# A change to a kernel

A Trainium2 kernel in raw Bass. Each change is traced through the code before it is run; then its result is given, and at the end why.

## The inputs

From the reference program:

~~~python
D_MODEL = 2048
BATCH = 1
SEQ = 256
DEPTH = 2
GRID_W = 64
CTX_LEN = 256
D_MLSTM = D_MODEL // 2
N_MLSTM_HEADS = 4
MLSTM_HEAD_DIM = D_MLSTM // N_MLSTM_HEADS
MLSTM_CHUNK = 64
QK_CONV = 3
N_DIR = 2
D_POOL = D_MODEL - D_MLSTM
POOL_WINDOWS = (2, 4, 8, 16)
N_POOL_GROUPS = len(POOL_WINDOWS)
POOL_GROUP_DIM = D_POOL // N_POOL_GROUPS
N_GATE = 2 * N_DIR * N_MLSTM_HEADS
N_IN_EVEN = 5 * D_MLSTM + N_GATE + 2 * D_POOL
EVEN_SPLITS = (D_MLSTM, 2 * D_MLSTM, 3 * D_MLSTM, 4 * D_MLSTM, 5 * D_MLSTM,
               5 * D_MLSTM + N_GATE, 5 * D_MLSTM + N_GATE + D_POOL)
D_SGU = D_MODEL
N_SGU_HEADS = 8
SGU_HEAD_DIM = D_SGU // N_SGU_HEADS
SGU_CHUNK = 128
N_IN_ODD = 3 * D_SGU
N_EVEN = (DEPTH + 1) // 2
N_ODD = DEPTH // 2
DEEPNORM_ALPHA = (2.0 * DEPTH) ** 0.25
DEEPNORM_BETA = (8.0 * DEPTH) ** -0.25
LN_EPS = 1e-5
DEPTH_2 = 1
PLE_DIM = 256
RMS_EPS = 1e-6
N_HEADS = 16
QK_NOPE_DIM = 128
QK_ROPE_DIM = 64
V_HEAD_DIM = 128
QK_HEAD_DIM = QK_NOPE_DIM + QK_ROPE_DIM
def setup_inputs(seed=0):
    out = dict(first_inputs(seed))
    for name, value in second_inputs(seed + 1).items():
        if name != "x":
            out[name + "_2"] = value
    return out
def setup_inputs(seed=0):
    import zlib
    import numpy as np
    out = dict(_drawn_inputs(seed))
    spreads = {}
    factors = {'ctx': 2.855,
     'conv_qk': 2.719,
     'b_igate': 64.0,
     'mh_norm_g': 5.963,
     'pool_scale': 4.221,
     'sgu_ln_g': 4.774,
     'sgu_ln_b': 7.933,
     'b_sp': 3.501,
     'b_gate_2': 8.0,
     'q_norm_2': 4.816,
     'kv_norm_2': 3.941,
     'b_rg_a_2': 64.0,
     'b_rg_x_2': 64.0,
     'ple_norm_2': 26.025,
     'conv_b_2': 5.63,
     'ffn_norm_2': 2.923}
    for name, (base, spread) in spreads.items():
        noise = np.random.default_rng([zlib.crc32(name.encode()), seed]).standard_normal(out[name].shape)
        drawn = base * np.exp(spread * noise) if base else spread * noise
        out[name] = __import__('jax').numpy.asarray(drawn.astype(out[name].dtype))
    for name, factor in factors.items():
        out[name] = (out[name] * factor).astype(out[name].dtype)
    return out
~~~

## The kernel

This version passes the check below. Parts that the changes do not touch are left out, as marked.

~~~python
from contextlib import ExitStack
import numpy as np
import concourse.bass as bass
from concourse import mybir
F32 = mybir.dt.float32
F32R = mybir.dt.float32r
U32 = mybir.dt.uint32
F16 = mybir.dt.float16
ALU = mybir.AluOpType
ACT = mybir.ActivationFunctionType
AX = mybir.AxisListType.X
P = 128
T = 256
# ... lines 14 to 20 left out
NH = 4
ALPHA = 4.0 ** 0.25
LN_EPS = 1e-5
RMS_EPS = 1e-6
ROW = 64
PAD = 8
ROWP = ROW + 2 * PAD
# ... lines 28 to 32 left out
GR = 4
NG = KC // GR
# ... lines 35 to 104 left out
    for name, pattern, iters, tiles, eng in STAGES:
        s = Stage()
        s.name, s.pattern, s.iters, s.tiles, s.eng = name, pattern, iters, tiles, eng
# ... lines 108 to 130 left out
def program(nc, A, out):
    with ExitStack() as ctx:
# ... lines 133 to 147 left out
        cond = fixed("cond", [P, KC, 2], F32)
        mrow = fixed("mrow", [64, T], F32)
        erow = fixed("erow", [64, T], F32)
        acol = fixed("acol", [P, 2, 4, 4], F32)
# ... lines 152 to 156 left out
        def zone(name, kb, shape, dt=F32):
            off = z0 + int(kb * KB)
            assert off + int(np.prod(shape[1:])) * 4 <= nc.sbuf_usable_end, (name, off)
            return place(name, shape, dt, off)
        bank = [ctx.enter_context(nc.psum_tensor(f"bank{i}", [P, 512], F32)) for i in range(8)]
        sems = {}
        def S(name):
            if name not in sems:
                sems[name] = ctx.enter_context(nc.semaphore(name))
            return sems[name]
# ... lines 167 to 175 left out
        ident, ones = C("ident"), C("ones")
        def bc(ap, n):
            return ap.unsqueeze(1).to_broadcast([ap.shape[0], n, ap.shape[1]])
        def flat(ap):
            return ap.rearrange("p a b -> p (a b)")
        xl = [zone("xl_hi", 0, [P, KC, T], F32R), zone("xl_lo", 16, [P, KC, T], F32R)]
        xc = [zone("xc_hi", 32, [P, KC, T], F32R), zone("xc_lo", 48, [P, KC, T], F32R)]
# ... lines 183 to 190 stand in the diff
        gt = zone("gate_t", 102, [64, 512])
        gw = zone("gate_w", 104, [64, 512])
        gp = zone("gate_p", 106, [64, 512])
        gq = zone("gate_q", 108, [64, 512])
        sigo = zone("sig_o", 32, [P, 8, T])
# ... lines 196 to 208 stand in the diff
        hsq = zone("h_square", 117.25, [P, T])
        arow = zone("ada_rows", 114, [4, 2, 512])
        ch = zone("cond_parts", 110, [P, KC, 4], F32R)
# ... lines 212 to 285 left out
        def _(sp):
            sp.dma_start(cond[:], A["cond"]).then_inc(S("cond_in"), 16)
# ... lines 288 to 319 left out
            sp.wait_ge(S("out_done"), 16 * NG)
# ... lines 321 to 333 left out
        def _(pool):
# ... lines 335 to 343 left out
            for s in ORDER[1:]:
                if s.npi:
                    def body(it, last):
                        for j in range(s.npi):
# ... lines 348 to 351 left out
                            for f in range(2):
                                b = (2 * (s.n0 + j) + f) % NBUF
                                pool.wait_ge(hi_done, 2 * n + f + 1)
                                pool.tensor_tensor(lb[b][:], ring[slot][:, f * HALF:(f + 1) * HALF],
                                                   hb[b][:].bitcast(F32), ALU.subtract).then_inc(lo_done, 1)
# ... lines 357 to 364 left out
        def _(pe):
            def moving_ready(name, g):
# ... lines 367 to 370 left out
                else:
                    pe.wait_ge(S(done + "_dve"), uses * (NG - n) + g - n + 1)
            def n_unit(s, movs, per_tile, it, j):
                n_tiles = s.tiles // len(movs)
                n = s.n0 + j + it * s.npi
                for f in range(2):
                    b = (2 * (s.n0 + j) + f) % NBUF
                    pe.wait_ge(lo_done, 2 * n + f + 1)
                    for i in range(8 * f, min(8 * f + 8, n_tiles * per_tile)):
# ... lines 380 to 383 left out
                        if k == 0:
                            pe.wait_ge(tile_free[s.eng], s.base + tile[-1] + 1 + it * (s.npi * s.tiles))
# ... lines 386 to 421 left out
            def feature_sum(src, dst, ready, value, done):
                n = src.shape[1]
                for k in range(n):
                    if k % GR == 0 and (k == 0 or n == KC):
                        pe.wait_ge(S(ready), value + k // GR)
                    mm = pe.matmul(dst, ones, src[:, k, :], start=(k == 0), stop=(k == n - 1))
                mm.then_inc(S(done), 1)
            def acc_sum(dst, value, done):
                pe.wait_ge(S("h_acc"), value)
                pe.matmul(dst, ones, hacc[:], start=True, stop=True).then_inc(S(done), 1)
# ... lines 432 to 446 left out
            def ada_turn(g):
                pe.wait_ge(S("ada_rows"), 2 * g + 2)
                if g:
                    pe.wait_ge(S("mod_ready"), g)
                for b in range(2):
                    for c in range(GR):
                        mm = pe.matmul(bank[6][:, 4 * (b * GR + c):4 * (b * GR + c) + 4],
                                       arow[:, b, c * P:(c + 1) * P], ident[0:4, 0:4],
                                       start=True, stop=True, skip_group_check=True)
                mm.then_inc(S("ada_cols"), 1)
            def both_sets(dst, w, b, i, mvs, k, first, last):
                for w_, x in ((w[0], 0), (w[0], 1), (w[1], 0)):
                    for m, mv in enumerate(mvs):
                        mm = pe.matmul(dst[:, m * T:(m + 1) * T], w_[b][:, (i % 8) * P:(i % 8 + 1) * P], mv[x][:, k, :],
                                       start=(first and w_ is w[0] and x == 0 and m == 0), stop=(last and w_ is w[1]),
                                       skip_group_check=True)
# ... lines 463 to 465 left out
            for n, (kind, g, i) in enumerate(FIRST):
                for gt_ in range(NG):
# ... lines 468 to 488 left out
            def v_transposes(i):
# ... lines 490 to 493 left out
                pe.wait_ge(S("v_tok"), i + 1)
                for t in range(4):
                    mm = pe.transpose(bank[6][:, t * P:(t + 1) * P],
                                      vst[:, i % 4, 1 - t // 2, (t % 2) * P:(t % 2 + 1) * P], ident)
                mm.then_inc(S("vt_done"), 1)
            v_transposes(0)
# ... lines 500 to 520 stand in the diff
            pe.wait_ge(tile_free["D"], TILES + PLAN["poolw"].td)
            for g in range(4):
                for j in range(2):
                    for k in range(2):
                        i = (g * 2 + k) * 2 + j
                        mv = upad[:, 2 * g + k, :].rearrange("p (r c) -> p r c", r=4)[:, :, PAD:PAD + ROW]
# ... lines 527 to 541 stand in the diff
                for t in range(4):
                    for c in range(2):
                        mm = pe.matmul(bank[5 + t // 2][:, (t % 2) * T:(t % 2 + 1) * T],
                                       kk[:, 2 * hd + c, t * P:(t + 1) * P], qq[:, 2 * hd + c, :],
                                       start=(c == 0), stop=(c == 1), skip_group_check=True)
                mm.then_inc(S("scores_done"), 1)
            def prob_value(i):
                hd, d = i // 2, i % 2
# ... lines 550 to 587 stand in the diff
            run("v1", [xl])
            acc_sum(bank[5][:, 0:T], 2, "lnv_sum")
            feature_sum(sq1, bank[6][:, 0:T], "lnv_in", 1, "lnv_sum")
            run("u1", [xl], mid=(1, lambda: ada_sum(4)))
            pe.wait_ge(S("v1_norm"), NG)
            for g in range(8):
                if g >= 2:
                    pe.wait_ge(S("v1_tok"), g - 1)
                for i in range(4):
                    j = 4 * g + i
                    mm = pe.transpose(bank[5 + g % 2][:, i * P:(i + 1) * P], vf[:, j % 16, (j // 16) * P:(j // 16 + 1) * P],
                                      ident)
# ... lines 600 to 606 stand in the diff
                    pe.wait_ge(S("sgu_read"), c - 3)
                for t in range(2):
                    mm = pe.matmul(b[:, t * P:(t + 1) * P], vt1[:, t, c * P:(c + 1) * P],
                                   w[:, (c // 2) * P:(c // 2 + 1) * P], start=True, stop=True, skip_group_check=True)
# ... lines 611 to 632 left out
            for g in range(8):
                if g >= 2:
                    pe.wait_ge(S("v2_tok"), g - 1)
                for i in range(4):
                    j = 4 * g + i
                    mm = pe.transpose(bank[5 + g % 2][:, i * P:(i + 1) * P], v2f[:, j % 16, (j // 16) * P:(j // 16 + 1) * P], ident)
# ... lines 639 to 667 left out
            def att_values(hd):
# ... lines 669 to 673 left out
                pe.matmul(bank[5 + hd % 2][:, P:T], vt2[:, 1, hd * P:(hd + 1) * P], ptt[hd % 2][:, T:T + P],
                          start=False, stop=True, skip_group_check=True).then_inc(S("att_o"), 1)
# ... lines 676 to 688 left out
            for c in range(KC):
# ... lines 690 to 692 left out
                ma = pe.matmul(b[:, 0:T], wa[:, c * P:(c + 1) * P], xcv[:, c, :], start=True, stop=True,
                               skip_group_check=True)
                mx_ = pe.matmul(b[:, T:2 * T], wx[:, c * P:(c + 1) * P], xcv[:, c, :], start=True, stop=True,
                                skip_group_check=True)
# ... lines 697 to 771 left out
        def _(act):
            def hi(n, place):
                slot, loads, n_static = place
                act.wait_ge(slot_loaded[slot], 16 * loads)
                for f in range(2):
                    b = (2 * n_static + f) % NBUF
                    act.wait_ge(half_done, 2 * n + f + 1)
                    act.activation(hb[b][:], ring[slot][:, f * HALF:(f + 1) * HALF], ACT.Copy).then_inc(hi_done, 1)
# ... lines 780 to 792 left out
            def by_group(dst, src, func, ready, before, done):
                for g in range(NG):
                    act.wait_ge(S(ready), before + g + 1)
                    act.activation(flat(dst[:, g * GR:(g + 1) * GR, :]), flat(src[:, g * GR:(g + 1) * GR, :]), func
                                   ).then_inc(S(done), 1)
            roots = [0]
            def root(ap):
                roots[0] += 1
                act.preload_act_table(ACT.Sqrt)
                act.wait_ge(S("var_ready"), roots[0])
                act.activation(ap, ap, ACT.Sqrt).then_inc(S("root_done"), 1)
            def run(name, evac=None, first=(), mid=None, table=None):
                s = PLAN[name]
                if table is not None:
                    act.preload_act_table(table)
# ... lines 808 to 820 left out
                return t[:, bass.ds(i, 1), :].rearrange("p a t -> p (a t)")
# ... lines 822 to 828 stand in the diff
                act.activation(arow[:, b, :], bank[4 + b][0:4, :], ACT.Copy).then_inc(S("ada_rows"), 1)
            def x_hi(g):
                for m, (pair, src) in enumerate(((xl, tl_), (xc, tc_))):
                    act.wait_ge(S("xm_tmp"), 2 * g + m + 1)
                    act.activation(flat(pair[0][:, g * GR:(g + 1) * GR, :]), flat(src[:, g * GR:(g + 1) * GR, :]), ACT.Copy
                                   ).then_inc(S("xm_hi"), 1)
            for n in range(NFIRST + 1):
                for g in range(NG):
# ... lines 837 to 851 left out
            run("gates")
# ... lines 853 to 859 stand in the diff
                    act.wait_ge(S("h1_ready"), 1)
                act.activation(flat(h[:]), flat(h[:]), ACT.Copy, scale=ALPHA).then_inc(S(f"ax{i}"), 1)
# ... lines 862 to 878 stand in the diff
                    act.activation(flat(hq[:]), flat(hs[:, 2 * g:2 * g + 2, :]), ACT.Square
                                   ).then_inc(S("hn_sq"), 1)
                if i >= 4 and i % 2 == 0:
                    root(hr[:, (i - 4) // 2, :])
            by_group(xl[0], y0, ACT.Copy, "y0", 0, "y0_hi")
# ... lines 884 to 886 left out
            by_group(xl[0], tx, ACT.Copy, "xm1_tmp", 0, "xm1_hi")
# ... lines 888 to 890 left out
            run("u1", lambda i, ps: act.activation(at_chunk(uu, i), ps, ACT.Copy))
            run("z1", lambda i, ps: act.activation(at_chunk(zz, i), ps, ACT.Silu), table=ACT.Silu)
            by_group(yh[0], uu, ACT.Copy, "y1", 0, "y1_hi")
# ... lines 894 to 896 left out
            def rms(i):
                if i in (1, 3):
                    by_group(rq, h, ACT.Square, "h_ready", (i // 2) * NG, "rms_in")
                root(rstd[:])
                if i < 4:
                    by_group(xl[0], rt, ACT.Copy, "rms_t", (i - 1) * NG, "n2_hi")
            rms(1)
            act.dma_start(con2[:], A["con2"]).then_inc(S("con2_in"), 16)
            def c_square(i, a, b, dst):
                act.wait_ge(S("c_evac"), i)
                act.activation(flat(csq[:, dst:dst + b - a, :]), flat(cr[:, a:b, :]), ACT.Square).then_inc(S("csq"), 1)
            def c_hi(i, a, b, dst):
                act.wait_ge(S("c_norm"), i)
                act.activation(flat(cn[0][:, dst:dst + b - a, :]), flat(cr[:, a:b, :]), ACT.Copy).then_inc(S("cn_hi"), 1)
# ... lines 911 to 918 left out
            def o_hi(hd):
                act.wait_ge(S("att_o"), hd + 1)
                act.activation(oh[0][:, hd, :], bank[5 + hd % 2][:, 0:T], ACT.Copy).then_inc(S("o_hi"), 1)
            for hd in range(HEADS):
                act.wait_ge(S("att_max"), hd + 1)
                for t, a, n in ((1, 0, T), (0, T, P)):
                    act.activation(sm[hd % 2][:, a:a + n], sm[hd % 2][:, a:a + n], ACT.Exp,
                                   bias=mx[:, 2 * (hd % 4) + t:2 * (hd % 4) + t + 1],
# ... lines 927 to 934 left out
            act.activation(lam_s[:], lam_s[:], ACT.Exp, scale=-1.0).then_inc(S("lam_exp"), 1)
            for c in range(KC):
# ... lines 937 to 941 left out
                act.activation(xr[:, c, :], b[:, 0:T], ACT.Sigmoid, bias=V("b_ra", c)).then_inc(S("rg_r"), 1)
                if c >= 2:
                    act.wait_ge(S("ix_used"), c - 1)
                act.activation(rw[:, c % 2, :], b[:, T:2 * T], ACT.Sigmoid, bias=V("b_rx", c)).then_inc(S("rg_used"), 1)
            def decay():
                act.wait_ge(S("la_ready"), 1)
                act.activation(flat(xr[:]), flat(la[:]), ACT.Exp).then_inc(S("a_ready"), 1)
            def tanh():
                act.wait_ge(S("a_ready"), 1)
                act.activation(flat(la[:]), flat(la[:]), ACT.Tanh).then_inc(S("a_ready"), 1)
            def mult_root():
                act.wait_ge(S("m2_ready"), 1)
                act.activation(flat(la[:]), flat(la[:]), ACT.Sqrt).then_inc(S("mult_ready"), 1)
# ... lines 955 to 971 left out
            def gate_exp():
                act.wait_ge(S("topk_done"), 1)
                act.activation(flat(bv[:].rearrange("p t h k -> p t (h k)")),
                               flat(bv[:].rearrange("p t h k -> p t (h k)")), ACT.Exp).then_inc(S("gate_e"), 1)
# ... lines 976 to 1001 left out
            act.activation(flat(pt_r[:, 0, :, :]), flat(pt_x[:]), ACT.Copy).then_inc(S("p_hi"), 1)
# ... lines 1003 to 1006 left out
        def _(dve):
            seq_sem = S("dve_seq")
            seq = [0, 0]
            def go(ins):
                seq[0] += 1
                return ins.then_inc(seq_sem, 1)
            def sync():
                dve.wait_ge(seq_sem, seq[1] + seq[0])
# ... lines 1015 to 1081 left out
            def lo(pair, src, hi_name, value, done):
                dve.wait_ge(S(hi_name), value)
                dve.tensor_tensor(pair[1], src, pair[0].bitcast(F32), ALU.subtract).then_inc(S(done), 1)
# ... lines 1085 to 1100 left out
            def inv_sqrt(dst, total, n, eps):
                go(dve.tensor_scalar(dst, total, 1.0 / n, eps, ALU.mult, ALU.add))
                event("var_ready")
                dve.wait_ge(S("root_done"), events["var_ready"])
                go(dve.reciprocal(dst, dst)); sync()
            def group(t, g):
                return t[:, g * GR:(g + 1) * GR, :]
            def layer_norm(x, total, sum_sem, centred, each, name, scaled=None):
                dve.wait_ge(S(sum_sem), 1)
                for g in range(NG):
                    dve.scalar_tensor_tensor(group(x, g), bc(total[0][:, 0:T], GR), -1.0 / D, group(x, g),
                                             ALU.mult, ALU.add).then_inc(S(centred), 1)
                dve.wait_ge(S(centred), NG)
                dve.wait_ge(S(sum_sem), 2)
                inv_sqrt(rstd[:], total[1][:, 0:T], D, LN_EPS)
                for g in range(NG):
                    go(dve.tensor_tensor(group(x, g), group(x, g), bc(rstd[:], GR), ALU.mult)); sync()
                    for c in range(g * GR, (g + 1) * GR):
                        each(c)
                    event(name)
# ... lines 1121 to 1130 left out
            def acc_done(s):
                dve.wait_ge(tile_free["D"], TILES + s.td + s.npi * s.iters * s.tiles)
                event("h_acc")
            def event(name):
                sync()
                dve.memset(tick[:], 0.0).then_inc(S(name), 1)
                dve.wait_ge(S(name), events.setdefault(name, 0) + 1)
                events[name] += 1
            events = {}
            for i, (sem_, n) in enumerate(((half_done, NBUF), (tile_free["D"], TILES), (tile_free["A"], TILES),
# ... lines 1141 to 1147 stand in the diff
                if g == 0:
                    dve.wait_ge(S("vec_in"), 16)
                for b, first, one in ((0, 16, 1.0), (1, 0, 0.0)):
                    cols = bank[6][:, 16 * b:16 * b + 16].rearrange("p (c s) -> p c s", s=4)
                    part = mod[:, first + GR * g:first + GR * (g + 1), :]
                    bias = V("ada_b", first + GR * g, GR).unsqueeze(2).to_broadcast([P, GR, 2])
                    go(dve.scalar_tensor_tensor(part, cols[:, :, 0:2], one, bias, ALU.add, ALU.add)); sync()
                    go(dve.tensor_tensor(part, cols[:, :, 2:4], part, ALU.add))
                event("mod_ready")
                for x, s, tmp, name in ((h, 0, tl_, "x_in"), (tc_, 1, tc_, "ctx_in")):
# ... lines 1158 to 1161 left out
                    event("xm_tmp")
            def x_lo(g):
                for m, (pair, src) in enumerate(((xl, tl_), (xc, tc_))):
                    lo([group(pair[0], g), group(pair[1], g)], group(src, g), "xm_hi", 2 * g + m + 1, "xm_lead")
            for n in range(NFIRST + 1):
                for g in range(NG):
# ... lines 1168 to 1171 left out
                for f in range(2 if n < NFIRST else 0):
                    b = (2 * n + f) % NBUF
                    dve.wait_ge(hi_done, 2 * n + f + 1)
                    dve.tensor_tensor(lb[b][:], ring[n % RING][:, f * HALF:(f + 1) * HALF], hb[b][:].bitcast(F32),
                                      ALU.subtract).then_inc(lo_done, 1)
            dve.wait_ge(half_done, NBUF + 2 * NFIRST)
            dve.wait_ge(S("xm_lead"), 2 * NG)
# ... lines 1179 to 1192 left out
            go(dve.scalar_tensor_tensor(gt[:], gf[:], -1.0, gf[:], ALU.mult, ALU.max))
            event("gate_abs")
# ... lines 1195 to 1201 stand in the diff
                    ada(sv, j, 0)
                dve.wait_ge(half_done, NBUF + 2 * (sv.n0 + j) + 2)
# ... lines 1204 to 1214 left out
            go(dve.tensor_tensor(gf[:], gf[:], gq[:], ALU.subtract))
            go(dve.memset(gp[:], 0.0)); sync()
            def scan(dst, src, other, op, init):
                go(dve.tensor_tensor_scan(dst[0:4, :], src[0:4, :], other[0:4, :], init, op, op))
                go(dve.tensor_tensor_scan(dst[32:36, T - 1::-1], src[32:36, T - 1::-1], other[32:36, T - 1::-1],
                                          init, op, op)); sync()
                go(dve.tensor_tensor_scan(dst[32:36, 2 * T - 1:T - 1:-1], src[32:36, 2 * T - 1:T - 1:-1],
# ... lines 1222 to 1235 stand in the diff
                go(dve.tensor_scalar(at(dst, i, a, a + T), ps, vcol(name, 8 + i), None, ALU.mult)); sync()
                go(dve.scalar_tensor_tensor(at(dst, i, a + 1, a + T), ps[:, 0:T - 1], vcol(name, i),
# ... lines 1238 to 1245 stand in the diff
                    ada(s, j, it)
                    dve.wait_ge(half_done, NBUF + 2 * (s.n0 + j + it * s.npi) + 2)
                    for m in range(2):
                        conv3("conv_k", kk, it * s.npi + j, bank[(s.t0 + 2 * j + m) % TILES][:, 0:T], T - m * T
                              ).then_inc(tile_free["D"], 1)
                    if j < 3:
# ... lines 1252 to 1257 stand in the diff
            ada_only("zm")
# ... lines 1259 to 1264 left out
            dve.wait_ge(S("ada_sum"), 3)
# ... lines 1266 to 1271 stand in the diff
                go(dve.tensor_tensor(pa[:, :, 1:80], u[:, :, 0:79], u[:, :, 1:80], ALU.add)); sync()
# ... lines 1273 to 1277 left out
                go(dve.tensor_tensor(oth[:, :, 0:ROW], res[:, :, PAD:PAD + ROW],
                                     bc(C("invcnt", g * ROW, (g + 1) * ROW), 8), ALU.mult)); sync()
                go(dve.tensor_tensor(u[:, :, PAD:PAD + ROW], oth[:, :, 0:ROW], u[:, :, PAD:PAD + ROW], ALU.subtract))
                sync()
            event("pooled")
# ... lines 1283 to 1287 left out
            event("yp_done")
# ... lines 1289 to 1321 stand in the diff
                for b in range(2):
                    go(dve.scalar_tensor_tensor(a[:, 2 * b:2 * b + 2, :],
                                                bank[5 + b][:].rearrange("p (t q) -> p t q", t=2), 1.0 / 16,
# ... lines 1325 to 1341 stand in the diff
                x = hs[:, 2 * g:2 * g + 2, :]
                dve.wait_ge(S("root_done"), value)
                go(dve.reciprocal(hr[:, g, :], hr[:, g, :])); sync()
                go(dve.tensor_tensor(x, x, bc(hr[:, g, :], 2), ALU.mult)); sync()
                for c in (2 * g, 2 * g + 1):
                    go(dve.scalar_tensor_tensor(silm[:, c, :], hs[:, c, :], V("mh_g", c), silm[:, c, :],
                                                ALU.mult, ALU.mult))
# ... lines 1349 to 1356 stand in the diff
                    probs(i)
                if 1 <= i <= 2 * NH:
                    h_math(i - 1)
                if i >= 3 and i % 2:
                    head_centre((i - 3) // 2)
                if 2 <= i <= 2 * NH and i % 2 == 0:
                    head_gate((i - 2) // 2)
                if i >= 4 and i % 2 == 0:
                    head_out((i - 4) // 2, value)
            for g in range(2):
                event("y0")
# ... lines 1368 to 1390 left out
            event("h1_ready")
# ... lines 1392 to 1401 left out
            for g in range(8):
                dve.wait_ge(S("v1_tp"), g + 1)
                dve.tensor_copy(vt1[:, g // 4, (g % 4) * 512:(g % 4 + 1) * 512], bank[5 + g % 2][:]
# ... lines 1405 to 1411 stand in the diff
                b_sp = slot_sp[:, HALF + (c // 2) * P:HALF + (c // 2 + 1) * P]
                dve.wait_ge(S("sgu_done"), c + 1)
                dve.tensor_tensor(vst1[:, c % 2, :].rearrange("p (n t) -> p n t", n=2),
                                  bank[4 + c % 4][:, 0:T].rearrange("p (n t) -> p n t", n=2), bc(b_sp, 2), ALU.add
# ... lines 1416 to 1424 left out
            for g in range(NG):
# ... lines 1426 to 1429 left out
                event("y1")
# ... lines 1431 to 1438 left out
            def normed(i, g, dst, name):
                dve.wait_ge(S("rms_sum"), i)
                inv_sqrt(rstd[:], bank[0 if i == 3 else 7][:, 0:T], D, RMS_EPS)
                def body(c):
                    go(dve.scalar_tensor_tensor(at(dst, c), at(h, c), vcol(g, c), rstd[:], ALU.mult, ALU.mult))
# ... lines 1444 to 1448 left out
            def c_ready(n):
                dve.wait_ge(tile_free["D"], TILES + PLAN["cc"].td + n)
                event("c_evac")
# ... lines 1452 to 1540 left out
            def conv4(i, ps, _):
                x = at(xcv, i)
                go(dve.tensor_scalar(x, ps, vcol("conv_w", 48 + i), vcol("conv_b", i), ALU.mult, ALU.add)); sync()
                for j in (2, 1, 0):
                    ins = dve.scalar_tensor_tensor(at(xcv, i, 3 - j, T), ps[:, 0:T - 3 + j], vcol("conv_w", 16 * j + i),
# ... lines 1546 to 1628 left out
            for t in range(2):
# ... lines 1630 to 1636 left out
                dst = gg[:, t, 2, :, :]
# ... lines 1638 to 1675 left out
            for r in range(2):
                def hot_2(i, k, r=r):
                    dve.tensor_tensor(oe[k][:], places[:, r * I2:(r + 1) * I2, :],
                                      bc(picked[:, 1, bass.ds(i * TG, TG)], I2), ALU.is_equal).then_inc(S("hot_2"), 1)
# ... lines 1680 to 1769 left out
def layout(a):
# ... lines 1771 to 1854 left out
    cond = np.ascontiguousarray(np.stack([columns(a["c"][0]), columns(a["c_ctx"])], 2))
# ... lines 1856 to 1869 left out
~~~

## The check

Each version is built for the chip and then run in the instruction-level simulator with its race detector on. The run must end, and the outputs must be finite and agree with the reference within bounds. A version can fail by a data race, a semaphore race, a deadlock, NaN or inf, wrong values, a read of memory that it has not written, or a refusal by the build. The simulator fills memory that was never written with NaN and refuses most reads of bytes that still belong to an earlier tile.

## Change 1, to the kernel above

~~~diff
--- before.py
+++ after.py
@@ -183,8 +183,8 @@
         tc_ = zone("tmp_ctx", 66, [P, KC, T])
         tl_ = zone("tmp_lat", 82, [P, KC, T])
         kk = zone("k0", 66, [P, 8, 512])
-        vv = zone("v0", 82, [P, 4, 1024])
-        qq = zone("q0", 98, [P, 8, T])
+        vv = zone("v0", 82, [P, 4, NH, 257])
+        qq = zone("q0", 98.0625, [P, 8, T])
         vst = zone("vstage", 66, [P, 4, 2, T])
         gi = zone("gate_i", 98, [64, 512])
         gf = zone("gate_f", 100, [64, 512])
@@ -196,13 +196,13 @@
         y0 = zone("y0", 40, [P, KC, T])
         silm, silp = y0[:, 0:8, :], y0[:, 8:16, :]
         upad = zone("u_pad", 56, [P, 8, 4 * ROWP])
-        ps_ = [zone("pool_a", 106, [P, 8, ROWP]), zone("pool_b", 108.5, [P, 8, ROWP])]
+        ps_ = [zone("pool_a", 106.0625, [P, 8, ROWP]), zone("pool_b", 108.5625, [P, 8, ROWP])]
         pt = [zone("probs0", 0, [P, 4, T]), zone("probs1", 4, [P, 4, T])]
         hs = zone("h_sum", 8, [P, 8, T])
-        ebc = [zone("ebc0", 16, [P, T]), zone("ebc1", 17, [P, T])]
-        dn = zone("dn", 18, [P, T])
-        dn2 = zone("dn2", 19, [P, T])
-        ht = zone("h_tmp", 20, [P, 2, T])
+        mb = zone("m_rows", 16, [P, 2 * NH, T])
+        hk = [zone("h_tok0", 24, [P, 2, T]), zone("h_tok1", 26, [P, 2, T])]
+        ecol = zone("e_cols", 112, [P, 2, 2, NH])
+        dcol = zone("den_cols", 112.0625, [P, 2, 2])
         hq = zone("h_sq", 106, [P, 2, T])
         hr = zone("h_rstd", 108, [P, 4, T])
         hacc = zone("h_acc", 116.25, [P, T])
@@ -500,21 +500,35 @@
             pe.wait_ge(S("v_lead"), 8)
             run("v", [xl, xc], extra=lambda it, j: v_transposes(j + 1))
             ada_sum(0)
-            pe.wait_ge(S("a_rows"), 1)
+            pe.wait_ge(S("gate_rows"), 1)
             for d in range(2):
                 for t in range(4):
                     mm = pe.matmul(bank[5][:, (d * 4 + t) * 4:(d * 4 + t) * 4 + 4],
                                    gi[:, t * P:(t + 1) * P], ident[0:64, 32 * d:32 * d + 4],
                                    start=True, stop=True, skip_group_check=True)
-            mm.then_inc(S("a_cols"), 1)
+            mm.then_inc(S("gate_cols"), 1)
             run("k", [xl, xc], extra=lambda it, j: v_transposes(j + 5) if j < 3 else None)
             ada_sum(1)
+            pe.wait_ge(S("rows_ready"), 1)
+            for d in range(2):
+                for t in range(2):
+                    at_ = 32 + (d * 2 + t) * 4
+                    mm = pe.matmul(bank[5][:, at_:at_ + 4], erow[:, t * P:(t + 1) * P],
+                                   ident[0:64, 32 * d:32 * d + 4], start=True, stop=True, skip_group_check=True)
+            mm.then_inc(S("gate_cols"), 1)
             run("q", [xl])
             run("o", [xl])
             run("zm", [xl])
             run("up", [xl])
             ada_sum(2)
             run("zp", [xl])
+            pe.wait_ge(S("mod_ready"), NG + 1)
+            for i in range(2 * NH):
+                pick = ident[0:64, 32 * (i % 2) + i // 2:32 * (i % 2) + i // 2 + 1].to_broadcast([64, P])
+                mm = pe.matmul(bank[4 + i // 2][:, (i % 2) * T:(i % 2 + 1) * T], pick, mrow[:], start=True, stop=True,
+                               skip_group_check=True)
+                if i % 2:
+                    mm.then_inc(S("bc_done"), 1)
             w = slot_wait("poolw")
             pe.wait_ge(S("pooled"), 1)
             pe.wait_ge(tile_free["A"], TILES + PLAN["poolw"].ta)
@@ -527,15 +541,6 @@
                         mm = pe.matmul(bank[g][:, j * T:(j + 1) * T], w[:, i * P:(i + 1) * P], mv,
                                        start=(k == 0), stop=(k == 1), skip_group_check=True)
             mm.then_inc(plain_done, 1)
-            def gates_bc(i):
-                hd, d = i // 2, i % 2
-                if i >= 1:
-                    pe.wait_ge(S("bc_used"), i)
-                for r, row in enumerate((mrow, erow)):
-                    pick = ident[0:64, 32 * d + hd:32 * d + hd + 1].to_broadcast([64, P])
-                    mm = pe.matmul(bank[7][:, r * T:(r + 1) * T], pick, row[:], start=True, stop=True,
-                                   skip_group_check=True)
-                mm.then_inc(S("bc_done"), 1)
             def scores(hd):
                 if hd >= 1:
                     pe.wait_ge(S("probs_ready"), 2 * hd)
@@ -550,38 +555,46 @@
                 pe.wait_ge(S("probs_ready"), i + 1)
                 if i >= 2:
                     pe.wait_ge(S("num_used"), i - 1)
-                order = [(0, 0, T), (1, 0, T), (2, 0, T), (3, P, T)] if d == 0 else \
-                        [(0, 0, T), (1, 0, T), (3, 0, T), (2, 0, P)]
-                num, den = bank[2 * (i % 2)], bank[2 * (i % 2) + 1]
-                for c in range(3):
-                    for n, (t, a, b) in enumerate(order):
-                        dst = den[:, a:b] if c == 2 else num[:, c * T + a:c * T + b]
-                        lhs = ones if c == 2 else vv[:, t, hd * 256 + c * P:hd * 256 + (c + 1) * P]
-                        mm = pe.matmul(dst, lhs, pt[i % 2][:, t, a:b], start=(n == 0), stop=(n == 3),
-                                       skip_group_check=True)
+                for c in range(2):
+                    tiles = ([0, 1, 2], [0, 1, 2, 3])[c] if d == 0 else ([0, 1, 3, 2], [0, 1, 3])[c]
+                    for n, t in enumerate(tiles):
+                        mm = pe.matmul(bank[2 * (i % 2) + c][:, 0:257], pt[i % 2][:, t, c * P:(c + 1) * P], vv[:, t, hd, :],
+                                       start=(n == 0), stop=(n == len(tiles) - 1), skip_group_check=True)
                 mm.then_inc(S("num_done"), 1)
-            pe.wait_ge(S("rows_ready"), 1)
-            pe.wait_ge(S("k_silu"), 1)
-            pe.wait_ge(S("q_silu"), 1)
-            pe.wait_ge(S("v_tok"), 8 + 1)
-            pe.wait_ge(S("yp_done"), 1)
-            gates_bc(0)
-            scores(0)
+            def turn_head(g):
+                pe.wait_ge(S("h_tok"), g + 1)
+                if g:
+                    pe.wait_ge(S("hn_in"), g)
+                for c in range(2):
+                    for t in range(2):
+                        mm = pe.transpose(bank[4][:, c * T + t * P:c * T + (t + 1) * P], hk[g % 2][:, t, c * P:(c + 1) * P],
+                                          ident)
+                mm.then_inc(S("h_turned"), 1)
             def head_sum(g, r):
                 pe.wait_ge(S("hn_in") if r == 0 else S("hn_sq"), g + 1)
+                if r == 0 and g:
+                    pe.wait_ge(S("var_ready"), g)
                 for c in range(2):
-                    mm = pe.matmul(bank[4][:, r * T:(r + 1) * T], ones, hs[:, 2 * g + c, :] if r == 0 else hq[:, c, :],
+                    mm = pe.matmul(bank[7][:, r * T:(r + 1) * T], ones, hs[:, 2 * g + c, :] if r == 0 else hq[:, c, :],
                                    start=(c == 0), stop=(c == 1), skip_group_check=True)
                 mm.then_inc(S("hn_sum"), 1)
-            for i in range(2 * NH + 2):
-                if i + 1 < 2 * NH:
-                    gates_bc(i + 1)
+            pe.wait_ge(S("qk_silu"), 2)
+            pe.wait_ge(S("v_tok"), 8 + 1)
+            pe.wait_ge(S("scan_in"), 2)
+            pe.wait_ge(S("bc_kept"), NH)
+            scores(0)
+            pe.wait_ge(S("yp_done"), 1)
+            for i in range(2 * NH + 3):
                 if i % 2 == 1 and i // 2 + 1 < NH:
                     scores(i // 2 + 1)
                 if i < 2 * NH:
                     prob_value(i)
-                if i >= 2:
-                    head_sum((i - 2) // 2, i % 2)
+                if i >= 2 and i % 2 == 0 and (i - 2) // 2 < NH:
+                    turn_head((i - 2) // 2)
+                if i >= 3 and i % 2:
+                    head_sum((i - 3) // 2, 0)
+                if i >= 4 and i % 2 == 0:
+                    head_sum((i - 4) // 2, 1)
             run("out0", [xl], extra=lambda it, j: ada_sum(3) if j == 14 else None)
             acc_sum(bank[5][:, 0:T], 1, "ln0_sum")
             feature_sum(sq0, bank[6][:, 0:T], "ln0_in", 1, "ln0_sum")
@@ -600,7 +613,7 @@
                 mm.then_inc(S("v1_tp"), 1)
             w = slot_wait("wsp")
             pe.wait_ge(S("v1_tok"), 8)
-            pe.wait_ge(S("mod_g1"), 1)
+            pe.wait_ge(S("mod_ready"), NG + 2)
             for c in range(KC):
                 b = bank[4 + c % 4]
                 if c >= 4:
@@ -822,7 +835,7 @@
             act.wait_ge(S("cond_in"), 16)
             act.activation(flat(cond[:]), flat(cond[:]), ACT.Silu).then_inc(S("cond_ready"), 1)
             act.wait_ge(S("cond_ready"), 1)
-            act.activation(ch[:, :, 0:2], cond[:], ACT.Copy).then_inc(S("cond_hi"), 1)
+            act.activation(ch[:, :, 0:2], cond[:], ACT.Copy).then_inc(S("cond_ready"), 1)
             act.wait_ge(S("init"), 1)
             s0 = PLAN["first"]
             def ada_row(b):
@@ -853,7 +866,7 @@
             act.wait_ge(S("gate_abs"), 1)
             act.activation(gw[:], gt[:], ACT.Exp, scale=-1.0).then_inc(S("gate_exp"), 1)
             run("v")
-            act.wait_ge(S("m_rows"), 1)
+            act.wait_ge(S("gate_rows"), 2)
             act.activation(erow[:], erow[:], ACT.Exp, scale=-1.0).then_inc(S("rows_ready"), 1)
             def alpha_x(i):
                 if i:
@@ -862,17 +875,40 @@
             run("k", first=(lambda: alpha_x(0),))
             run("q")
             act.wait_ge(tile_free["D"], TILES + PLAN["q"].td)
-            act.activation(flat(kk[:]), flat(kk[:]), ACT.Silu).then_inc(S("k_silu"), 1)
+            act.activation(flat(kk[:]), flat(kk[:]), ACT.Silu).then_inc(S("qk_silu"), 1)
             act.wait_ge(tile_free["D"], TILES + PLAN["o"].td)
-            act.activation(flat(qq[:]), flat(qq[:]), ACT.Silu).then_inc(S("q_silu"), 1)
+            act.activation(flat(qq[:]), flat(qq[:]), ACT.Silu).then_inc(S("qk_silu"), 1)
             run("o", lambda i, ps: act.activation(at_chunk(sigo, i), ps, ACT.Sigmoid), table=ACT.Sigmoid)
             run("zm", lambda i, ps: act.activation(at_chunk(silm, i), ps, ACT.Silu), table=ACT.Silu)
             run("up")
             run("zp", lambda i, ps: act.activation(at_chunk(silp, i), ps, ACT.Silu), table=ACT.Silu)
+            act.preload_act_table(ACT.Exp)
+            for b in range(NH):
+                act.wait_ge(S("bc_done"), b + 1)
+                act.activation(flat(mb[:, 2 * b:2 * b + 2, :]), bank[4 + b][:], ACT.Copy).then_inc(S("bc_kept"), 1)
+            act.wait_ge(S("bc_kept"), NH)
+            act.wait_ge(S("scan_in"), 1)
+            def weights(i):
+                hd, d = i // 2, i % 2
+                if i >= 2:
+                    act.wait_ge(S("num_done"), i - 1)
+                for t in range(4):
+                    ins = act.activation(pt[i % 2][:, t, :], mb[:, i, :], ACT.Exp, scale=-1.0,
+                                         bias=acol[:, d, t, hd:hd + 1])
+                ins.then_inc(S("gexp"), 1)
+            def forward_h(hd):
+                act.wait_ge(S("den_f"), hd + 1)
+                if hd >= 2:
+                    act.wait_ge(S("h_turned"), hd - 1)
+                for c in range(2):
+                    ins = act.activation(hk[hd % 2][:, c, :], bank[c][:, 0:T], ACT.Copy, scale=dcol[:, 0, c:c + 1])
+                ins.then_inc(S("h_half"), 1)
+            weights(0)
             for i in range(2 * NH + 3):
-                if i < 2 * NH:
-                    act.wait_ge(S("args"), i + 1)
-                    act.activation(flat(pt[i % 2][:]), flat(pt[i % 2][:]), ACT.Exp, scale=-1.0).then_inc(S("gexp"), 1)
+                if i + 1 < 2 * NH:
+                    weights(i + 1)
+                if i >= 1 and i % 2 and (i - 1) // 2 < NH:
+                    forward_h((i - 1) // 2)
                 if i >= 3 and i % 2:
                     g = (i - 3) // 2
                     act.wait_ge(S("hc"), g + 1)
@@ -1141,7 +1177,7 @@
                                            (S("v_tok"), 1), (S("g_done"), 2), (S("g_used"), 2),
                                            (S("init"), 1))):
                 dve.memset(rstd[:, i:i + 1], 0.0).then_inc(sem_, n)
-            dve.wait_ge(S("cond_hi"), 1)
+            dve.wait_ge(S("cond_ready"), 2)
             dve.tensor_tensor(ch[:, :, 2:4], cond[:], ch[:, :, 0:2].bitcast(F32), ALU.subtract).then_inc(S("cond_lo"), 1)
             def modulated(g):
                 dve.wait_ge(S("ada_cols"), g + 1)
@@ -1195,7 +1231,7 @@
             s = sv = PLAN["v"]
             def v_out(i):
                 dve.wait_ge(S("vt_done"), i + 1)
-                dve.tensor_copy(vv[:, :, i * P:(i + 1) * P], bank[6][:].rearrange("p (t f) -> p t f", t=4)
+                dve.tensor_copy(vv[:, :, i // 2, (i % 2) * P:(i % 2 + 1) * P], bank[6][:].rearrange("p (t f) -> p t f", t=4)
                                 ).then_inc(S("v_tok"), 1)
             def v_step(j):
                 if j >= 1:
@@ -1222,14 +1258,14 @@
                                           other[32:36, 2 * T - 1:T - 1:-1], dst[32:36, 0:1], op, op)); sync()
             scan(gt, gf, gp, ALU.add, 0.0)
             go(dve.tensor_tensor(gi[:], gi[:], gt[:], ALU.subtract))
-            event("a_rows")
+            event("gate_rows")
             v_step(1)
             scan(gw, gi, gi, ALU.max, 0.0)
             go(dve.tensor_copy(mrow[:], gw[:, T:2 * T]))
             go(dve.tensor_tensor(erow[:], gw[:, T:2 * T], gt[:, T:2 * T], ALU.add))
             sync()
             go(dve.tensor_scalar(erow[:], erow[:], -88.0, None, ALU.max))
-            event("m_rows")
+            event("gate_rows")
             for j in range(2, 4):
                 v_step(j)
             def conv3(name, dst, i, ps, a):
@@ -1238,8 +1274,9 @@
                                             at(dst, i, a + 1, a + T), ALU.mult, ALU.add)); sync()
                 return dve.scalar_tensor_tensor(at(dst, i, a, a + T - 1), ps[:, 1:T], vcol(name, 16 + i),
                                                 at(dst, i, a, a + T - 1), ALU.mult, ALU.add)
-            dve.wait_ge(S("a_cols"), 1)
-            go(dve.tensor_copy(acol[:].rearrange("p d t h -> p (d t h)"), bank[5][:, 0:32])); sync()
+            dve.wait_ge(S("gate_cols"), 1)
+            go(dve.tensor_copy(acol[:].rearrange("p d t h -> p (d t h)"), bank[5][:, 0:32]))
+            event("scan_in")
             s = PLAN["k"]
             def k_body(it):
                 for j in range(s.npi):
@@ -1252,6 +1289,8 @@
                         v_out(j + 5)
             ada_start(1)
             loop(s.iters, 4 * s.npi, k_body)
+            go(dve.memset(vv[:, :, :, T:T + 1], 1.0))
+            event("scan_in")
             ada_start(2)
             run("q", lambda i, ps, _: conv3("conv_q", qq, i, ps, 0), per=2 * 4)
             ada_only("o")
@@ -1266,6 +1305,9 @@
             go(dve.tensor_tensor(mod[:, 32:48, 0], bank[4][:, 96:112], V("ada_b", 32, KC), ALU.add))
             go(dve.tensor_tensor(mod[:, 48:64, 0], bank[4][:, 80:96], V("ada_b", 48, KC), ALU.add))
             go(dve.scalar_tensor_tensor(mod[:, 64:80, 0], bank[4][:, 64:80], 1.0, V("ada_b", 64, KC), ALU.add, ALU.add))
+            event("mod_ready")
+            dve.wait_ge(S("gate_cols"), 2)
+            go(dve.tensor_copy(ecol[:].rearrange("p d t h -> p (d t h)"), bank[5][:, 32:48]))
             pa, pb_ = ps_[0], ps_[1]
             for g in range(4):
                 u = upad[:, 2 * g:2 * g + 2, :].rearrange("p c (r w) -> p (c r) w", r=4)
@@ -1289,33 +1331,32 @@
             tri = {0: C("tri_u"), 1: C("tri_l")}
             def h_math(i):
                 hd, d = i // 2, i % 2
-                num, den = bank[2 * (i % 2)], bank[2 * (i % 2) + 1]
+                nums = bank[2 * (i % 2)], bank[2 * (i % 2) + 1]
                 dve.wait_ge(S("num_done"), i + 1)
-                go(dve.scalar_tensor_tensor(dn[:], den[:, 0:T], -1.0, ebc[i % 2][:], ALU.mult, ALU.max)); sync()
-                go(dve.tensor_tensor(dn2[:], den[:, 0:T], dn[:], ALU.max)); sync()
-                go(dve.reciprocal(dn[:], dn2[:])); sync()
-                dst = hs[:, 2 * hd:2 * hd + 2, :] if d == 0 else ht[:]
-                dve.tensor_tensor(dst, num[:].rearrange("p (c t) -> p c t", c=2), bc(dn[:], 2), ALU.mult
-                                  ).then_inc(S("num_used"), 1)
-                dve.wait_ge(S("num_used"), i + 1)
-                if d == 1:
-                    go(dve.tensor_tensor(hs[:, 2 * hd:2 * hd + 2, :], hs[:, 2 * hd:2 * hd + 2, :], ht[:], ALU.add))
-                    sync()
-            def probs_args(i):
-                hd, d = i // 2, i % 2
-                dve.wait_ge(S("bc_done"), i + 1)
-                for t in range(4):
-                    go(dve.tensor_scalar(pt[i % 2][:, t, :], bank[7][:, 0:T], acol[:, d, t, hd:hd + 1], 0.0,
-                                         ALU.subtract, ALU.max))
-                dve.tensor_copy(ebc[i % 2][:], bank[7][:, T:2 * T]).then_inc(S("bc_used"), 1)
-                dve.wait_ge(S("bc_used"), i + 1)
-                event("args")
+                for c in range(2):
+                    go(dve.scalar_tensor_tensor(dcol[:, d, c:c + 1], nums[c][:, T:T + 1], -1.0,
+                                                ecol[:, d, c, hd:hd + 1], ALU.mult, ALU.max))
+                sync()
+                for c in range(2):
+                    go(dve.tensor_tensor(dcol[:, d, c:c + 1], nums[c][:, T:T + 1], dcol[:, d, c:c + 1], ALU.max))
+                sync()
+                go(dve.reciprocal(dcol[:, d, :], dcol[:, d, :]))
+                if d == 0:
+                    event("den_f")
+                    return
+                sync()
+                dve.wait_ge(S("h_half"), hd + 1)
+                for c in range(2):
+                    go(dve.scalar_tensor_tensor(hk[hd % 2][:, c, :], nums[c][:, 0:T], dcol[:, d, c:c + 1],
+                                                hk[hd % 2][:, c, :], ALU.mult, ALU.add))
+                event("h_tok")
             def probs(i):
                 hd, d = i // 2, i % 2
                 dve.wait_ge(S("gexp"), i + 1)
                 a = pt[i % 2]
                 for t, q in ((2, 0), (3, 1)):
-                    go(dve.tensor_tensor(a[:, t, q * P:(q + 1) * P], a[:, t, q * P:(q + 1) * P], tri[d], ALU.mult))
+                    go(dve.scalar_tensor_tensor(a[:, t, q * P:(q + 1) * P], a[:, t, q * P:(q + 1) * P], 1.0, tri[d],
+                                                ALU.min, ALU.mult))
                 sync()
                 if d == 0:
                     dve.wait_ge(S("scores_done"), hd + 1)
@@ -1325,17 +1366,18 @@
                                                 a[:, 2 * b:2 * b + 2, :], ALU.mult, ALU.mult))
                 event("probs_ready")
             def head_gate(g):
-                x = hs[:, 2 * g:2 * g + 2, :]
-                go(dve.tensor_tensor(x, x, sigo[:, 2 * g:2 * g + 2, :], ALU.mult))
+                dve.wait_ge(S("h_turned"), g + 1)
+                go(dve.tensor_tensor(hs[:, 2 * g:2 * g + 2, :], bank[4][:].rearrange("p (c t) -> p c t", c=2),
+                                     sigo[:, 2 * g:2 * g + 2, :], ALU.mult))
                 event("hn_in")
             def head_centre(g):
                 x = hs[:, 2 * g:2 * g + 2, :]
                 dve.wait_ge(S("hn_sum"), 2 * g + 1)
-                go(dve.scalar_tensor_tensor(x, bc(bank[4][:, 0:T], 2), -1.0 / 256, x, ALU.mult, ALU.add))
+                go(dve.scalar_tensor_tensor(x, bc(bank[7][:, 0:T], 2), -1.0 / 256, x, ALU.mult, ALU.add))
                 event("hc")
             def head_var(g):
                 dve.wait_ge(S("hn_sum"), 2 * g + 2)
-                go(dve.tensor_scalar(hr[:, g, :], bank[4][:, T:2 * T], 1.0 / 256, LN_EPS, ALU.mult, ALU.add))
+                go(dve.tensor_scalar(hr[:, g, :], bank[7][:, T:2 * T], 1.0 / 256, LN_EPS, ALU.mult, ALU.add))
                 event("var_ready")
                 return events["var_ready"]
             def head_out(g, value):
@@ -1349,8 +1391,6 @@
                 if g % 2:
                     event("y0")
             for i in range(2 * NH + 3):
-                if i < 2 * NH:
-                    probs_args(i)
                 if i >= 4 and i % 2 == 0:
                     value = head_var((i - 4) // 2)
                 if i < 2 * NH:
@@ -1405,7 +1445,7 @@
                                 ).then_inc(S("v1_tok"), 1)
             dve.wait_ge(S("ada_sum"), 5)
             go(dve.tensor_tensor(mod[:, 80:96, 0], bank[4][:, 128:144], V("ada_b", 80, KC), ALU.add))
-            event("mod_g1")
+            event("mod_ready")
             slot_sp = ring[PLAN["wsp"].u0 % RING]
             dve.wait_ge(tile_free["A"], TILES + PLAN["z1"].ta)
             for c in range(KC):
~~~

### Trace

1. The hunks, in order.
- Zones: `vv` becomes `[P, 4, NH, 257]` at 82. `qq` moves to 98.0625, `pool_a` to 106.0625 and `pool_b` to 108.5625. `ebc`, `dn`, `dn2` and `ht` go. `mb` (16), `hk` (24, 26), `ecol` (112) and `dcol` (112.0625) are new. `hq` stays at 106, `hr` at 108.
- PE gate part: `a_rows`/`a_cols` become `gate_rows`/`gate_cols`. `erow` is turned into bank 5 columns 32:48. Eight broadcasts of `mrow` go to banks 4 to 7 after `zp`.
- PE head part: `gates_bc` is removed. Numerator and denominator share one 257-column matmul with tokens on partitions. `turn_head` uses bank 4 and `head_sum` bank 7.
- PE late: the wait on `mod_g1` becomes `mod_ready` at NG + 2.
- ACT: `cond_hi` merges into `cond_ready`, and `k_silu`/`q_silu` into `qk_silu`. The `bc_kept` copies, `weights` and `forward_h` are new.
- DVE: `v_out` is reindexed. `scan_in` is raised twice, a ones column is set in `vv`, and `ecol` is copied from bank 5. `h_math`, `probs`, `head_gate`, `head_centre` and `head_var` are rewritten, and `probs_args` is removed.

2. `vv` against `gi`. `vv` takes 4·4·257·4 = 16448 bytes, ending at 98.0625 KB, so its last 64 bytes lie on `gi`. Those are t=3, hd=3, columns 241 to 256. They are written by `v_out(7)` (in k, at j=2) and by the ones memset. The last printed reads of `gi` are the scan into `gw` and PE's column matmuls. The DVE passes `dve.wait_ge(S("gate_cols"), 1)` before k, which closes PE's reads, and the `sync()` in `scan` closes the DVE's own.

3. Merged semaphores. `cond_ready` is raised twice by ACT, the second after a wait on 1, and the DVE waits for 2. `gate_rows` is raised by two DVE events: PE waits for 1, ACT for 2. `gate_cols` is raised only by PE, whose matmuls complete in order. `mod_ready` counts NG in the first part, then NG + 1 and NG + 2, matching both waits. `qk_silu` has one producer, a FIFO engine. No count is met by a foreign increment.

4. Broadcasts into banks 4 to 7. PE, after `run("zp", [xl])`:
`pe.wait_ge(S("mod_ready"), NG + 1)`, then for i = 0, 1 it writes bank 4; for i = 2, 3 it writes `bank[5][:, 0:T]` and `[:, T:2 * T]`; then banks 6 and 7.
What is still being read there? The `mod` lines read bank 4, and `event("mod_ready")` begins with `sync()`, so bank 4 is released.

5. Bank 5 on the DVE. The order of the added lines is:
`event("mod_ready")`
`dve.wait_ge(S("gate_cols"), 2)`
`go(dve.tensor_copy(ecol[:]..., bank[5][:, 32:48]))`.
The copy stands after the increment PE waits on. Does anything else order it before PE's i=2 matmul? `gate_cols` at 2 orders only the `erow` matmuls before the copy. The copy raises `dve_seq`, on which no printed PE line waits. The next named DVE event, `pooled`, is awaited after the broadcast loop. `zp` is evacuated by ACT, so its `tile_free` comes from ACT; its operand halves come through `hi_done` (ACT) and `lo_done` (Pool). The DVE wait `ada_sum` at 3 precedes the copy and points from PE to DVE. So the read of columns 32:48 and the write of columns 0:256 of the same bank have no path between them. The body of PE's `run` is left out, but a path from this copy to a wait inside `zp` would have to begin with a DVE increment that follows the copy, and the printed ones offer no such path.

6. Cost of that pair. In time the DVE will usually copy while PE is still in `zp`, so the value may come out right; the ordering is nevertheless missing. The Trainium skill's PSUM page says a PE write and a VectorE read of one bank and quadrant must be guarded with a semaphore by bank, since the hardware neither arbitrates nor stalls. The race is a finding.

7. `mb`, `hk` and `pt` lie on `xl`. ACT writes `mb` after `bc_done`, raised by matmuls behind all of `zp`'s reads. `weights(0)` writes `pt` after `bc_kept` reaches NH. Closed. `turn_head` rewrites bank 4 only after PE waited for `bc_kept` NH.

8. Weights without the clamp: exp(acol − m) can overflow for masked keys. Diagonal blocks pass through `ALU.min` with 1.0 before the mask, so a value above 1 becomes 0 or 1. For d=0 the block t=3, c=0 may stay unbounded, but its tiles are `[0, 1, 2]`. For d=1, c=1 uses `[0, 1, 3]`, skipping t=2. PE reads neither unbounded block. The scale step touches them too.

9. Numerator banks. i=0 uses banks 0 and 1, i=1 banks 2 and 3, i=2 banks 0 and 1 again. The new `h_math` no longer raises `num_used` in printed lines, yet PE keeps `if i >= 2: pe.wait_ge(S("num_used"), i - 1)`. Is that line inside `prob_value`? The hunk shows it as context, so it stays. Do other increments exist? The old increment was the `tensor_tensor` in `h_math`, now deleted; neither `forward_h` (raises `h_half`) nor the `h_tok` event raises it.

10. Step 9 needs its context checked. The hunk reads `pe.wait_ge(S("probs_ready"), i + 1)`, `if i >= 2:`, `pe.wait_ge(S("num_used"), i - 1)`, all unmarked. At i=2 PE needs `num_used` ≥ 1. The initial memset list, whose printed part does not name it, ends at `init` and has left-out entries only before the `v_tok` line. The DVE's whole new `h_math` and head loop are printed, and ACT's `forward_h` too. With no increment, PE stops at i=2. The DVE then waits for `num_done` 3, ACT's `weights(4)` waits for `num_done` 3, and nobody advances. Every schedule meets this.

11. `qq` against `hq`. `qq` is 8192 bytes from 98.0625, ending at 106.0625 KB; `hq` begins at 106. ACT's Square for g=0 overwrites `qq[:, 7, 240:256]` before `scores(3)` reads it. PE's `hn_sq` wait at i=4 precedes `scores(3)` at i=5, so the order is fixed and on a chip head 3 would get wrong scores for 16 queries. This lies past the stop of step 10.

12. Operands: 257 fp32 columns fit a bank, `dcol` and `bias` are `[P, 1]`, and each DVE instruction in `h_math` has at most one PSUM tensor. `ecol` and `dcol` sit just past `hr`, which ends at 112. No refusal shows.

13. Weighing. Three faults stand: the unordered bank 5 pair (before the heads), the lost `num_used` increment at i=2 (certain on every schedule), and the `hq` overlap (later). The bank 5 pair is usually far apart in time, but the detector judges ordering, and it is met first in a run. The missing increment, however, leaves a wait that no instruction can satisfy, whatever the timing. Being certain, it ranks above a race that depends on how the detector pairs the accesses. The forecast is a hang, with the bank 5 race as the main alternative.

Verdict before the run: it deadlocks (chance of passing: 2 in 100).

### Result

The version failed with a data race.

~~~text
PsumBankConflict: PSUM bank conflict (core 0): PE WRITE(bank5) and the earlier DVE READ(bank5) both use PSUM bank 5, partitions 0-31, and nothing orders them: the earlier instruction is DVE instruction #340 and engine PE is only synchronized with DVE instructions through #339.
Prior Instruction I-25119 : DVE TensorCopy wait:S[gate_cols]>=2 out=[dt.float32@e_cols_99_set:[[16, 128], [1, 16]]] in=[dt.float32@bank5_set+32:[[512, 128], [1, 16]]]  update:S[dve_seq]++1
Current Instruction I-7737 :  PE Matmult out=[dt.float32@bank5_set:[[512, 128], [1, 256]]] in=[dt.float32@mrow_66_set:[[256, 64], [1, 256]], dt.float32@con_63_set+1:[[896, 64], [0, 128]]] start_tensor_calc=True stop_tensor_calc=True tile_size=(64, 128) tile_position=(0, 0) 
~~~

## Trying a fix

Step 5 found it: DVE #340 is the `ecol` copy of `bank5` columns 32:48, while `mod_ready` covers only #339, so PE's `mrow` broadcast is unordered. The copy must precede that event. Steps 10 and 11, and a `head_var` wait cycle, are mended too.

~~~diff
--- before.py
+++ after.py
@@ -204,5 +204,5 @@
         ecol = zone("e_cols", 112, [P, 2, 2, NH])
         dcol = zone("den_cols", 112.0625, [P, 2, 2])
-        hq = zone("h_sq", 106, [P, 2, T])
+        hq = zone("h_sq", 28, [P, 2, T])
         hr = zone("h_rstd", 108, [P, 4, T])
         hacc = zone("h_acc", 116.25, [P, T])
@@ -554,6 +554,6 @@
                 hd, d = i // 2, i % 2
                 pe.wait_ge(S("probs_ready"), i + 1)
-                if i >= 2:
-                    pe.wait_ge(S("num_used"), i - 1)
+                if i >= 2 and d == 0:
+                    pe.wait_ge(S("h_half"), hd)
                 for c in range(2):
                     tiles = ([0, 1, 2], [0, 1, 2, 3])[c] if d == 0 else ([0, 1, 3, 2], [0, 1, 3])[c]
@@ -588,4 +588,6 @@
                 if i % 2 == 1 and i // 2 + 1 < NH:
                     scores(i // 2 + 1)
+                if i >= 4 and i % 2 == 0:
+                    head_sum((i - 4) // 2, 1)
                 if i < 2 * NH:
                     prob_value(i)
@@ -594,6 +596,4 @@
                 if i >= 3 and i % 2:
                     head_sum((i - 3) // 2, 0)
-                if i >= 4 and i % 2 == 0:
-                    head_sum((i - 4) // 2, 1)
             run("out0", [xl], extra=lambda it, j: ada_sum(3) if j == 14 else None)
             acc_sum(bank[5][:, 0:T], 1, "ln0_sum")
@@ -1306,7 +1306,7 @@
             go(dve.tensor_tensor(mod[:, 48:64, 0], bank[4][:, 80:96], V("ada_b", 48, KC), ALU.add))
             go(dve.scalar_tensor_tensor(mod[:, 64:80, 0], bank[4][:, 64:80], 1.0, V("ada_b", 64, KC), ALU.add, ALU.add))
-            event("mod_ready")
             dve.wait_ge(S("gate_cols"), 2)
             go(dve.tensor_copy(ecol[:].rearrange("p d t h -> p (d t h)"), bank[5][:, 32:48]))
+            event("mod_ready")
             pa, pb_ = ps_[0], ps_[1]
             for g in range(4):
~~~

`mod_ready` now follows the copy. `h_half` releases banks 0 and 1; `probs_ready` already releases 2 and 3. `head_sum(0, 1)` now precedes `prob_value(4)`, whose `probs_ready` wait needs DVE past `head_var(0)`. `hq` takes 28 to 30 KB, above `hk` in spent `xl` space and clear of `qq`. Unbounded, unread weight blocks and left-out lines remain the risk; a pass is likely. Chance of passing: 77 in 100.

The patched version passed the check.

The run bears out the patch as a whole; the version was not run on a chip. Putting `event("mod_ready")` behind the `ecol` copy cures the reported race; no run tested the other four hunks alone. PE's broadcasts now also wait for that copy, and `prob_value` at even turns from 4 to 6 waits behind `head_sum`, an order that its `probs_ready` wait already required through `head_var`. The forecast's "unread weight blocks" is wrong: DVE's scale step reads them, only PE does not.

## Why change 1 failed

The deciding rule, from the message and the Trainium skill's PSUM page, is that accesses by two engines to one bank and quadrant must be ordered. The starting kernel had no `ecol` copy, and it broadcast into bank 7, from the second head turn on behind `bc_used`. On a chip an overlap raises `PSUM_COLLISION` and can give wrong data, and a late copy would read overwritten columns.

The trace in hindsight. Step 5 found the exact pair, step 6 called it a finding, and step 13 even said it is met first in a run. Step 13 then ranked the missing `num_used` increment above it because a race "depends on how the detector pairs the accesses". It does not: PE had no path from the copy on any schedule, and the broadcasts precede the head loop where PE would stop.

Step 10's stop is real by the printed lines, and ACT does block in `weights(4)` as it says, but its account of the DVE is wrong. At i=2 DVE passes `h_math(1)` and blocks in `head_gate(0)` on `dve.wait_ge(S("h_turned"), g + 1)`, before any wait for `num_done` 3. Step 10 is also wrong that the initial memset list has left-out entries: the kernel and the diff together print it whole, and it does not name `num_used`.

No step visited the further cycle at i=4 that the try names. The patched version breaks it on PE's side and leaves the DVE loop as it was.

To carry over. When a read of a PSUM bank is added, check that some path of increments and waits orders its completion before another engine's next write to the same bank and quadrant. Here, placing the read before the `sync()` and increment of the event that the writer waits on gives that path. A race on the path before a hang is reported first, however far apart the two accesses usually run.
